# A change to a kernel

A Trainium2 kernel in Tile. Each change is traced through the code before it is run; then its result is given, and at the end why.

## The inputs

From the reference program:

~~~python
D_MODEL = 1024
BATCH = 1
SEQ = 1024
DEPTH = 1
CHUNK = 64
Q_BLOCK = 128
PLE_DIM = 256
GDN_HEADS = 4
GDN_DK = 128
GDN_DV = 128
GDN_CONV = 4
MLA_HEADS = 4
MLA_NOPE = 128
MLA_ROPE = 64
MLA_V = 128
MLA_Q_LORA = 384
MLA_KV_LORA = 256
ROPE_THETA = 10000.0
D_FF = 2816
FFN_CONV = 3
ALPHA = (2.0 * DEPTH) ** 0.25
BETA = (8.0 * DEPTH) ** -0.25
NORM_EPS = 1e-6
GDN_QK = GDN_HEADS * GDN_DK
GDN_VW = GDN_HEADS * GDN_DV
D_IN = 2 * GDN_QK + 2 * GDN_VW + 2 * GDN_HEADS + MLA_Q_LORA + MLA_KV_LORA + MLA_ROPE
D_MIX = GDN_VW + MLA_HEADS * MLA_V
kernel_name = "hybrid_gdn_mla_convffn_deepnorm"
_drawn_inputs = setup_inputs
def setup_inputs(seed: int = 0) -> dict:
    key = jax.random.key(seed)
    ks = jax.random.split(key, 24)
    f32 = jnp.float32
    L = DEPTH
    def nrm(k, shape, scale):
        return jax.random.normal(k, shape, f32) * scale
    dt = jnp.exp(jax.random.uniform(ks[5], (L, GDN_HEADS), f32, math.log(1e-3), math.log(1e-1)))
    return {
        "x": nrm(ks[0], (BATCH, SEQ, D_MODEL), 1.0),
        "p": nrm(ks[1], (L, BATCH, SEQ, PLE_DIM), 1.0),
        "w_in": nrm(ks[2], (L, D_MODEL, D_IN), D_MODEL ** -0.5),
        "gdn_conv_w": nrm(ks[3], (L, GDN_CONV, 2 * GDN_QK + GDN_VW), GDN_CONV ** -0.5),
        "gdn_a_log": jnp.log(jax.random.uniform(ks[4], (L, GDN_HEADS), f32, 1.0, 16.0)),
        "gdn_dt_bias": dt + jnp.log(-jnp.expm1(-dt)),
        "gdn_norm_g": 1.0 + nrm(ks[6], (L, GDN_DV), 0.02),
        "mla_q_norm_g": 1.0 + nrm(ks[7], (L, MLA_Q_LORA), 0.02),
        "mla_w_q_up": nrm(ks[8], (L, MLA_Q_LORA, MLA_HEADS * (MLA_NOPE + MLA_ROPE)), MLA_Q_LORA ** -0.5),
        "mla_kv_norm_g": 1.0 + nrm(ks[9], (L, MLA_KV_LORA), 0.02),
        "mla_w_kv_up": nrm(ks[10], (L, MLA_KV_LORA, MLA_HEADS * (MLA_NOPE + MLA_V)), MLA_KV_LORA ** -0.5),
        "w_out": nrm(ks[11], (L, D_MIX, D_MODEL), BETA * D_MIX ** -0.5),
        "ln1_g": 1.0 + nrm(ks[12], (L, D_MODEL), 0.02),
        "ln1_b": nrm(ks[13], (L, D_MODEL), 0.02),
        "ffn_w_up": nrm(ks[14], (L, D_MODEL, 2 * D_FF), D_MODEL ** -0.5),
        "ffn_conv_w": nrm(ks[15], (L, FFN_CONV, 2 * D_FF), FFN_CONV ** -0.5),
        "ffn_conv_b": nrm(ks[16], (L, 2 * D_FF), 0.01),
        "ffn_w_down": nrm(ks[17], (L, D_FF, D_MODEL), BETA * D_FF ** -0.5),
        "ple_w_gate": nrm(ks[18], (L, D_MODEL, D_MODEL), D_MODEL ** -0.5),
        "ple_b_gate": nrm(ks[19], (L, D_MODEL), 0.01),
        "ple_w_proj": nrm(ks[20], (L, PLE_DIM, D_MODEL), BETA * PLE_DIM ** -0.5),
        "ln2_g": 1.0 + nrm(ks[21], (L, D_MODEL), 0.02),
        "ln2_b": nrm(ks[22], (L, D_MODEL), 0.02),
    }
def setup_inputs(seed=0):
    import zlib
    import numpy as np
    out = dict(_drawn_inputs(seed))
    spreads = {}
    factors = {'gdn_a_log': 2.87,
     'gdn_norm_g': 39.16,
     'mla_q_norm_g': 8.0,
     'mla_kv_norm_g': 8.0,
     'ln1_g': 2.844,
     'ln1_b': 2.722,
     'ffn_conv_b': 8.0,
     'ple_b_gate': 200.0,
     'ln2_g': 20.707,
     'ln2_b': 21.331}
    for name, (base, spread) in spreads.items():
        noise = np.random.default_rng([zlib.crc32(name.encode()), seed]).standard_normal(out[name].shape)
        drawn = base * np.exp(spread * noise) if base else spread * noise
        out[name] = __import__('jax').numpy.asarray(drawn.astype(out[name].dtype))
    for name, factor in factors.items():
        out[name] = (out[name] * factor).astype(out[name].dtype)
    return out
~~~

## The kernel

This version passes the check below. Parts that the changes do not touch are left out, as marked.

~~~python
from contextlib import ExitStack
import numpy as np
import concourse.bass as bass
import concourse.tile as tile
from concourse import mybir
from concourse._compat import with_exitstack
F32 = mybir.dt.float32
F32R = mybir.dt.float32r
I32 = mybir.dt.int32
AF = mybir.ActivationFunctionType
ALU = mybir.AluOpType
AX = mybir.AxisListType
P = 128
SEQ = 1024
D = 1024
NH = 4
NTB = SEQ // P
NKT = D // P
D_FF = 2816
NFT = D_FF // P
O_Z = 1536
O_A = 2048
O_CQ = 2056
O_CKV = 2440
O_KR = 2696
ALPHA = 2.0 ** 0.25
EPS = 1e-6
BIG = 2.0 ** 100
SCALE = 192.0 ** -0.5
GROUP = 2
def _constants():
    i = np.arange(P)
    ident = np.eye(P, dtype=np.float32)
    utri = (i[:, None] <= i[None, :]).astype(np.float32)
    trist = (i[:, None] > i[None, :]).astype(np.float32)
    mask = np.where(i[None, :] <= i[:, None], 0.0, -BIG).astype(np.float32)
    ones = np.ones((P, P), np.float32)
    mats = np.concatenate([ident, utri, trist, ones, mask], axis=1)
    inv = (10000.0 ** (-np.arange(0, 64, 2, dtype=np.float64) / 64.0)).astype(np.float32)
    ang = np.arange(SEQ, dtype=np.float32)[None, :] * inv[:, None]
    cos = np.cos(ang.astype(np.float64)).astype(np.float32)
    sin = np.sin(ang.astype(np.float64)).astype(np.float32)
    rope = np.stack([np.tile(cos, (4, 1)), np.tile(sin, (4, 1))])
    return np.ascontiguousarray(mats), np.ascontiguousarray(rope)
@with_exitstack
def hybrid_block_kernel(
    ctx: ExitStack,
    tc: tile.TileContext,
    x, p, w_in, gdn_conv_w, gdn_a_log, gdn_dt_bias, gdn_norm_g, mla_q_norm_g, mla_w_q_up,
    mla_kv_norm_g, mla_w_kv_up, w_out, ln1_g, ln1_b, ffn_w_up, ffn_conv_w, ffn_conv_b,
    ffn_w_down, ple_w_gate, ple_b_gate, ple_w_proj, ln2_g, ln2_b, c_mats, c_rope, out,
):
    nc = tc.nc
    xf, pf, of = x[0], p[0, 0], out[0]
    cpool = ctx.enter_context(tc.tile_pool(name="cpool", bufs=1))
    sb = ctx.enter_context(tc.tile_pool(name="sb", bufs=1))
    tiny = ctx.enter_context(tc.tile_pool(name="tiny", bufs=2))
    psum = ctx.enter_context(tc.tile_pool(name="psum", bufs=2, space=bass.MemoryType.PSUM))
    BUFS = {"s": 46, "gt": 14, "gp": 10, "raw": 3, "whi": 3, "wlo": 3}
    def sbuf(tag, shape, name, dt=F32):
        return sb.tile(shape, dt, tag=tag, bufs=BUFS[tag], name=name)
    def S(name, shape=None, dt=F32):
        return sbuf("s", shape or [P, 512], name, dt)
    def SR(name, shape=None):
        return S(name, shape, F32R)
    def H(name, shape=None, dt=F32):
        return sbuf("gt", shape or [P, 512], name, dt)
    def HR(name, shape=None):
        return H(name, shape, F32R)
    def A(name):
        return psum.tile([P, 1024], F32, tag="A", name=name)
    def B(name, shape=None):
        return psum.tile(shape or [P, 512], F32, tag="B", name=name)
    def G(name, shape=None):
        return psum.tile(shape or [P, 512], F32, tag="G", name=name)
    def T(name, n, dt=F32):
        return tiny.tile([P, n], dt, tag=name, name=name)
    def f32(ap):
        return ap.bitcast(F32)
    def split_w(src, shape, name):
        raw = sbuf("raw", shape, f"{name}_raw")
        if not isinstance(src, (list, tuple)):
            src = [(raw, src)]
        else:
            src = [(f(raw), s) for f, s in src]
        for d, s in src:
            nc.sync.dma_start(out=d, in_=s)
        hi = sbuf("whi", shape, f"{name}_hi", F32R)
        lo = sbuf("wlo", shape, f"{name}_lo", F32R)
        nc.scalar.copy(hi, raw)
        nc.vector.tensor_sub(lo, raw, f32(hi))
        return hi, lo
    def split(hi, lo, src):
        nc.scalar.copy(hi, src)
        nc.vector.tensor_sub(lo, src, f32(hi))
    def mm3(outs, nk, w_hi, w_lo, r_hi, r_lo):
        for i, o in enumerate(outs):
            for w, r, n in ((w_hi, r_hi, 0), (w_lo, r_hi, 1), (w_hi, r_lo, 2)):
                for k in range(nk):
                    nc.tensor.matmul(o, w(k), r(k, i), start=n == 0 and k == 0, stop=n == 2 and k == nk - 1)
    def rsqrt(y, v, n):
        t = T(f"rs_t{n}", n, I32)
        a = T(f"rs_a{n}", n)
        nc.vector.tensor_single_scalar(t, v.bitcast(I32), 1, op=ALU.logical_shift_right)
        nc.vector.tensor_scalar(y.bitcast(I32), t, -1.0, float(0x5F3759DF), op0=ALU.mult, op1=ALU.add)
        for _ in range(3):
            nc.vector.tensor_mul(a, v, y)
            nc.vector.scalar_tensor_tensor(a, a, -0.5, y, op0=ALU.mult, op1=ALU.mult)
            nc.vector.scalar_tensor_tensor(y, a, 1.5, y, op0=ALU.add, op1=ALU.mult)
    mats = cpool.tile([P, 5, P], F32, name="mats")
    nc.sync.dma_start(out=mats, in_=c_mats.rearrange("p (m c) -> p m c", c=P))
    ident, utri, trist, ones = (mats[:, i] for i in range(4))
    matr = cpool.tile([P, 3, P], F32R, name="matr")
    nc.vector.tensor_copy(matr[:, 0], ident)
    nc.vector.tensor_copy(matr[:, 1], utri)
    nc.vector.tensor_copy(matr[:, 2], mats[:, 4])
    identr, utrir, maskr = (matr[:, i] for i in range(3))
    gab = cpool.tile([P, 8], F32, name="gab")
    nc.gpsimd.dma_start(out=gab[:, 0:4], in_=gdn_dt_bias.partition_broadcast(P).rearrange("p o h -> p (o h)"))
    nc.gpsimd.dma_start(out=gab[:, 4:8], in_=gdn_a_log.partition_broadcast(P).rearrange("p o h -> p (o h)"))
    junk = cpool.tile([P, P], F32, name="junk")
    eps_t = cpool.tile([P, 1], F32, name="eps_t")
    nc.vector.memset(eps_t, EPS)
    xh = [[None, None] for _ in range(NKT)]
    xl = [[None, None] for _ in range(NKT)]
    xr = []
    for t in range(NTB):
        y = sbuf("gp", [P, 1024], f"xr{t}")
        nc.sync.dma_start(out=y, in_=xf[t * P:(t + 1) * P])
        xr.append(y)
    for hf in range(2):
        for k in range(NKT):
            ps = (B, G)[k % 2](f"xT{hf}{k}")
            for t in range(4):
                nc.tensor.transpose(ps[:, t * P:(t + 1) * P], xr[hf * 4 + t][:, k * P:(k + 1) * P], ident)
            xh[k][hf], xl[k][hf] = SR(f"xh{k}{hf}"), SR(f"xl{k}{hf}")
            split(xh[k][hf], xl[k][hf], ps)
    w_in_v = w_in[0].rearrange("(k p) f -> p k f", p=P)
    def project(name, cols, m=P):
        src = []
        at = 0
        for c0, n in cols:
            src.append((lambda raw, at=at, n=n: raw[:, :, at:at + n], w_in_v[:, :, c0:c0 + n]))
            at += n
        hi, lo = split_w(src, [P, NKT, m], name)
        ps = A(name)
        mm3([ps[0:m, 0:512], ps[0:m, 512:1024]], NKT, lambda k: hi[:, k], lambda k: lo[:, k],
            lambda k, i: xh[k][i], lambda k, i: xl[k][i])
        return ps
    def conv_taps(dst, ps, taps, width):
        for i in range(1, width):
            for hf in range(2):
                lo_t = i if hf == 0 else 0
                d = dst[hf][:, lo_t:512]
                s = ps[:, hf * 512 + lo_t - i:hf * 512 + 512 - i]
                nc.vector.scalar_tensor_tensor(d, s, taps[i], d, op0=ALU.mult, op1=ALU.add)
# ... lines 157 to 163 left out
    vec1 = cpool.tile([P, 54], F32, name="vec1")
    nc.vector.tensor_copy(vec1, pv)
    ps = project("w_rab", [(O_KR, 64), (O_A, 8)], 72)
    krr = [S("krr0", [64, 512]), S("krr1", [64, 512])]
    abT = [S("abT0", [8, 512]), S("abT1", [8, 512])]
    for hf in range(2):
# ... lines 170 to 175 left out
    gs = cpool.tile([P, 8, NTB, NH], F32, name="gs")
    beta, nbe, egc, erev, etot, rq, g_t, tmp32 = (gs[:, i] for i in range(8))
# ... lines 178 to 201 left out
    g_hi = cpool.tile([P, NTB, NH], F32R, name="g_hi")
    g_lo = cpool.tile([P, NTB, NH], F32R, name="g_lo")
# ... lines 204 to 217 left out
    def qkv_tile(f, name):
        ps = project(name, [(f * P, P)])
        y = [S(f"{name}_0"), S(f"{name}_1")]
        taps = [vec1[:, (3 - i) * 12 + f:(3 - i) * 12 + f + 1] for i in range(4)]
        for hf in range(2):
            nc.scalar.activation(y[hf], ps[:, hf * 512:hf * 512 + 512], AF.Identity, scale=taps[0])
        conv_taps(y, ps, taps, 4)
        for hf in range(2):
            nc.scalar.activation(y[hf], y[hf], AF.Silu)
        return y
    def heads(ap):
        return ap.rearrange("p (h c) -> p h c", c=P)
    def bc(col):
        return col.unsqueeze(2).broadcast_to([P, NH, P])
    def sumsq(dst, ps):
        for h in range(NH):
            nc.scalar.activation(junk, ps[:, h * P:(h + 1) * P], AF.Square, accum_out=dst[:, h:h + 1])
# ... lines 235 to 259 left out
        hf, c = t // 4, slice((t % 4) * P, (t % 4 + 1) * P)
        ps = G(f"kt_ps{t}")
        for h in range(NH):
            nc.tensor.transpose(ps[:, hs[h]], kt[h][hf][:, c], ident)
        ss, rk = T("k_ss", NH), T("k_rk", NH)
# ... lines 265 to 268 left out
        nc.vector.tensor_tensor(heads(kn), heads(ps), bc(rk), op=ALU.mult)
# ... lines 270 to 310 left out
    def inverse(t, PS):
# ... lines 312 to 344 left out
        nc.vector.tensor_copy(u[0:64, :, 64:128], pu2)
        nc.gpsimd.memset(u[32:64, :, 0:32], 0.0)
        nc.gpsimd.memset(u[96:128, :, 64:96], 0.0)
        nc.gpsimd.memset(u[64:128, :, 0:64], 0.0)
        yield
    for t in range(0, NTB, 2):
        for _ in zip(inverse(t, B), inverse(t + 1, G)):
            pass
# ... lines 353 to 358 left out
        ps = project(f"z{h}", [(O_Z + h * P, P)])
        for hf in range(2):
# ... lines 361 to 365 left out
    def load_chunk(name, a, t):
        y = H(f"{name}{t}")
        nc.sync.dma_start(out=heads(y), in_=qv_v[a, :, :, t * P:(t + 1) * P])
        return y
    def before(t):
        kk = kl[t][:, 0]
# ... lines 372 to 375 left out
        for h in range(NH):
            nc.tensor.matmul(qk[:, hs[h]], kk[:, hs[h]], qc[:, hs[h]], start=True, stop=True)
        nc.vector.tensor_mul(et, qk, et)
        qp = B(f"qt_ps{t}")
        for h in range(NH):
            nc.tensor.transpose(qp[:, hs[h]], qc[:, hs[h]], ident)
        ss, rr = T("q_ss", NH), T("q_rr", NH)
        sumsq(ss, qp)
        nc.vector.tensor_scalar_add(ss, ss, EPS)
        rsqrt(rr, ss, NH)
        nc.vector.tensor_scalar_mul(rq[:, t], rr, P ** -0.5)
        vc = load_chunk("vc", 0, t)
        vp = B(f"v_ps{t}")
        for h in range(NH):
            nc.tensor.transpose(vp[:, hs[h]], vc[:, hs[h]], ident)
        r = H(f"r{t}")
        nc.vector.tensor_tensor(heads(r), heads(vp), bc(beta[:, t]), op=ALU.mult)
        kd = H(f"kdc{t}")
        nc.sync.dma_start(out=kd, in_=kd_d[t])
        return qc, et, r, kd
    def step(t, state, r, kd):
        kk, u = kl[t][:, 0], kl[t][:, 1]
        if state is not None:
# ... lines 399 to 401 left out
            for h in range(NH):
                nc.vector.scalar_tensor_tensor(r[:, hs[h]], ks[:, hs[h]], nbe[:, t, h:h + 1], r[:, hs[h]], op0=ALU.mult, op1=ALU.add)
        vnp = G(f"vn_ps{t}")
        for h in range(NH):
            nc.tensor.matmul(vnp[:, hs[h]], u[:, hs[h]], r[:, hs[h]], start=True, stop=True)
        vn = H(f"vn{t}")
        nc.scalar.copy(vn, vnp)
        if t == NTB - 1:
            return vn, None
        sps = G(f"s_ps{t}")
        for h in range(NH):
            nc.tensor.matmul(sps[:, hs[h]], kd[:, hs[h]], vn[:, hs[h]], start=True, stop=True)
        new = H(f"state{t}")
        if state is None:
            nc.vector.tensor_copy(new, sps)
        else:
            for h in range(NH):
                nc.vector.scalar_tensor_tensor(new[:, hs[h]], state[:, hs[h]], etot[:, t, h:h + 1], sps[:, hs[h]], op0=ALU.mult, op1=ALU.add)
        return vn, new
    def after(t, state, qc, et, vn):
        o = H(f"o{t}")
        if state is not None:
# ... lines 424 to 426 left out
            for h in range(NH):
                nc.scalar.mul(o[:, hs[h]], o1[:, hs[h]], egc[:, t, h:h + 1])
        o2 = G(f"o2_ps{t}")
        for h in range(NH):
            nc.tensor.matmul(o2[:, hs[h]], et[:, hs[h]], vn[:, hs[h]], start=True, stop=True)
        if state is not None:
            nc.vector.tensor_add(o, o2, o)
        else:
            nc.vector.tensor_copy(o, o2)
        ms, f1, f2 = T("o_ms", NH), T("o_f1", NH), T("o_f2", NH)
        sumsq(ms, o)
        nc.vector.tensor_mul(f1, ms, rq[:, t])
        nc.vector.scalar_tensor_tensor(f1, f1, 1.0 / P, rq[:, t], op0=ALU.mult, op1=ALU.mult)
        nc.vector.tensor_scalar_add(f1, f1, EPS)
        rsqrt(f2, f1, NH)
        nc.vector.tensor_mul(f2, f2, rq[:, t])
        nc.vector.tensor_tensor(heads(o), heads(o), bc(f2), op=ALU.mult)
        return o
    def mix_out(t, o):
        op = B(f"oT_ps{t}")
        for h in range(NH):
            nc.tensor.transpose(op[:, hs[h]], o[:, hs[h]], ident)
        zc = load_chunk("zc", 2, t)
        nc.vector.scalar_tensor_tensor(zc, op, vec1[:, 48:49], zc, op0=ALU.mult, op1=ALU.mult)
        nc.sync.dma_start(out=mix_d[t // 4, :, :, (t % 4) * P:(t % 4 + 1) * P], in_=heads(zc))
    ready, stepped, outs = {}, {}, {}
    states = [None]
    def scan(t):
        if t < NTB:
            qc, et, r, kd = ready.pop(t)
            vn, new = step(t, states[-1], r, kd)
            stepped[t] = (states[-1], qc, et, vn)
            states.append(new)
        if t - 1 in stepped:
            outs[t - 1] = after(t - 1, *stepped.pop(t - 1))
        if t + 2 < NTB:
            ready[t + 2] = before(t + 2)
        if t - 2 in outs:
            mix_out(t - 2, outs.pop(t - 2))
    ready[0], ready[1] = before(0), before(1)
    def compress(name, col, n):
        raws, tot = [], None
        for f in range(n):
            ps = project(f"{name}{f}", [(col + f * P, P)])
            raw, sq = [], []
            for hf in range(2):
                c = slice(hf * 512, hf * 512 + 512)
                y, q2 = S(f"{name}{f}_{hf}"), S(f"{name}q{f}_{hf}")
                nc.vector.tensor_copy(y, ps[:, c])
                nc.scalar.activation(q2, ps[:, c], AF.Square)
                if tot is not None:
                    nc.gpsimd.tensor_tensor(tot[hf], tot[hf], q2, op=ALU.add)
                raw.append(y)
                sq.append(q2)
            raws.append(raw)
            tot = tot or sq
            yield raws, tot
    def compress_norm(name, n, gcol, raws, tot):
        hi, lo = [[None, None] for _ in range(n)], [[None, None] for _ in range(n)]
        ssp = A(f"{name}_ss")
        for hf in range(2):
            ss = ssp[:, hf * 512:hf * 512 + 512]
            nc.tensor.matmul(ss, ones, tot[hf], start=True, stop=True)
            rs = tot[hf]
            nc.scalar.activation(rs, ss, AF.Sqrt, scale=1.0 / (n * P), bias=eps_t)
            nc.vector.reciprocal(rs, rs)
            for f in range(n):
                y = raws[f][hf]
                nc.vector.scalar_tensor_tensor(y, y, vec1[:, gcol + f:gcol + f + 1], rs, op0=ALU.mult, op1=ALU.mult)
                hi[f][hf], lo[f][hf] = SR(f"{name}h{f}_{hf}"), SR(f"{name}l{f}_{hf}")
                split(hi[f][hf], lo[f][hf], y)
        return hi, lo
    for got in compress("ckv", O_CKV, 2):
        pass
    scan(0)
    ckh, ckl = compress_norm("ckv", 2, 52, *got)
    for f, got in enumerate(compress("cq", O_CQ, 3)):
# ... lines 504 to 507 left out
    for hf in range(2):
        for lst, i in ((cos, 0), (sin, 1)):
            y = S(f"rope{i}{hf}")
            nc.sync.dma_start(out=y, in_=c_rope[i, :, hf * 512:hf * 512 + 512])
            lst.append(y)
    k_hh, k_ll = [], []
    for hf in range(2):
# ... lines 515 to 520 left out
        nc.vector.tensor_add(c1[32:64], c1[32:64], c2[32:64])
        hh, ll = SR(f"k_hh{hf}"), SR(f"k_ll{hf}", [64, 512])
        split(hh[0:64], ll, c1)
        nc.sync.dma_start(out=f32(hh[64:128]), in_=f32(hh[0:64]))
        k_hh.append(hh)
        k_ll.append(ll)
    wq_v = mla_w_q_up[0].rearrange("(k p) (h c) -> p k h c", p=P, c=192)
    rps = []
    for i in range(2):
        hi, lo = split_w([(lambda raw, k=k: raw[:, k].rearrange("p (h c) -> p h c", c=32), wq_v[:, k, :, 128 + 32 * i:160 + 32 * i]) for k in range(3)],
                         [P, 3, P], f"wqr{i}")
        ps = A(f"qr{i}")
        mm3([ps[:, 0:512], ps[:, 512:1024]], 3, lambda k: hi[:, k], lambda k: lo[:, k],
            lambda k, i_: cqh[k][i_], lambda k, i_: cql[k][i_])
        rps.append(ps)
    q_rot = [[None, None] for _ in range(NH)]
    for hf in range(2):
# ... lines 538 to 543 left out
        nc.vector.tensor_sub(m[0], m[0], m[1])
        nc.vector.tensor_add(m[2], m[2], m[3])
        for h in range(NH):
            q_rot[h][hf] = SR(f"q_rot{h}_{hf}")
        for i in range(2):
            hi, lo = SR(f"qrh{i}{hf}"), SR(f"qrl{i}{hf}")
            split(hi, lo, m[2 * i])
            for h in range(NH):
                nc.sync.dma_start(out=f32(q_rot[h][hf][32 * i:32 * i + 32]), in_=f32(hi[32 * h:32 * h + 32]))
                nc.sync.dma_start(out=f32(q_rot[h][hf][64 + 32 * i:96 + 32 * i]), in_=f32(lo[32 * h:32 * h + 32]))
    wkv_v = mla_w_kv_up[0].rearrange("(k p) (h c) -> p k h c", p=P, c=256)
    mm_d = tc.dram_tile([NH, P, 2, 512], F32, name="mm_d")
    values, keys, queries = {}, {}, {}
    def value_pair(h):
        wh, wl = split_w([(lambda raw, k=k: raw[:, k].rearrange("p (h c) -> p h c", c=P), wkv_v[:, k, h:h + 2, 128:256]) for k in range(2)],
                         [P, 2, 256], f"wv{h}")
        values[h // 2] = []
        for t2 in range(NTB // 2):
            if t2 % 2 == 0:
                pa = A(f"v_{h}_{t2}").rearrange("p (a b c) -> p a b c", b=2, c=256)
            ps = pa[:, t2 % 2]
            for tt in range(2):
                t = 2 * t2 + tt
                c = slice((t % 4) * P, (t % 4 + 1) * P)
                mm3([ps[:, tt]], 2, lambda k: ckh[k][t // 4][:, c], lambda k: ckl[k][t // 4][:, c],
                    lambda k, i: wh[:, k], lambda k, i: wl[:, k])
            v = sbuf("gp", [P, 2, 2, 256], f"v{h}_{t2}", F32R)
            split(v[:, 0], v[:, 1], ps)
            values[h // 2].append(v)
    def up(name, src, nk, chi, clo):
        hi, lo = split_w(src, [P, nk, P], f"w{name}")
        ps = A(name)
        mm3([ps[:, 0:512], ps[:, 512:1024]], nk, lambda k: hi[:, k], lambda k: lo[:, k],
            lambda k, i: chi[k][i], lambda k, i: clo[k][i])
        oh, ol = [], []
        for hf in range(2):
            a, b = SR(f"{name}h{hf}"), SR(f"{name}l{hf}")
            split(a, b, ps[:, hf * 512:hf * 512 + 512])
            oh.append(a)
            ol.append(b)
        return oh, ol
    def head_in(h):
        keys[h] = up(f"kn{h}", wkv_v[:, :, h, 0:128], 2, ckh, ckl)
        queries[h] = up(f"qn{h}", wq_v[:, :, h, 0:128], 3, cqh, cql)
    def scores(h, qq):
        (knh, knl), (qnh, qnl) = keys[h], queries[h]
        prob = []
        for qb in (2 * qq, 2 * qq + 1):
            nk = (qb + 1) * P
            qs = slice((qb % 4) * P, (qb % 4 + 1) * P)
            hf = qb // 4
            ps = A(f"s{h}_{qb}")
            for b in range((nk + 511) // 512):
                n = max(256, min(512, nk - 512 * b))
                o_ = ps[:, b * 512:b * 512 + n]
                nc.tensor.matmul(o_, qnh[hf][:, qs], knh[b][:, 0:n], start=True, stop=False)
# ... lines 600 to 602 left out
                nc.tensor.matmul(o_, q_rot[h][hf][0:64, qs], k_ll[b][:, 0:n], start=False, stop=True)
            nc.vector.memset(ps[0:64, nk - 64:nk], -3.0e38)
            mx = T("mx", 1)
            nc.vector.tensor_reduce(mx, ps[:, 0:nk], axis=AX.X, op=ALU.max)
            nc.vector.tensor_scalar_mul(mx, mx, -SCALE)
            sm, rinv = T("sm", 1), T("rinv", 1)
            y = sbuf("gp", [P, 1024], f"p{h}_{qb}")
            nc.scalar.activation(y[:, 0:nk], ps[:, 0:nk], AF.Exp, bias=mx, scale=SCALE, accum_out=sm)
            nc.vector.reciprocal(rinv, sm)
            nc.vector.tensor_scalar_mul(y[:, 0:nk], y[:, 0:nk], rinv)
            prob.append(y)
        return prob
    def attend(h, qq, prob):
        pts = []
        for j2 in range(qq + 1):
            pt = G(f"pt{h}_{qq}_{j2}", [P, 2, 256])
            for jj in range(2):
                j = 2 * j2 + jj
                for qi in range(2):
                    d = pt[:, jj, qi * P:(qi + 1) * P]
                    if j > 2 * qq + qi:
                        nc.vector.memset(d, 0.0)
                    else:
                        nc.tensor.transpose(d, prob[qi][:, j * P:(j + 1) * P], ident)
            a, b = HR(f"pth{h}_{qq}_{j2}", [P, 2, 256]), HR(f"ptl{h}_{qq}_{j2}", [P, 2, 256])
            split(a, b, pt)
            pts.append((a, b))
        v = values[h // 2]
        vs = slice((h % 2) * P, (h % 2 + 1) * P)
        ov = B(f"ov{h}_{qq}", [P, 256])
        mm3([ov], 2 * qq + 2, lambda j: v[j // 2][:, 0, j % 2, vs], lambda j: v[j // 2][:, 1, j % 2, vs],
            lambda j, i: pts[j // 2][0][:, j % 2], lambda j, i: pts[j // 2][1][:, j % 2])
        y = H(f"ovs{h}_{qq}", [P, 256])
        nc.scalar.copy(y, ov)
        nc.sync.dma_start(out=mm_d[h, :, qq // 2, (qq % 2) * 256:(qq % 2) * 256 + 256], in_=y)
    value_pair(0)
# ... lines 639 to 641 left out
    for h in range(NH):
        for qq in range(NTB // 2):
            prob = scores(h, qq)
            if h == 0:
# ... lines 646 to 648 left out
            todo = (h, qq, prob)
            if qq == 1 and h < NH - 1:
                if h % 2 == 1:
                    value_pair(h + 1)
                head_in(h + 1)
    attend(*todo)
    def broadcast_row(name, src):
        y = [S(f"{name}0"), S(f"{name}1")]
        for i in range(2):
            nc.sync.dma_start(out=y[i], in_=src[:, i * 512:i * 512 + 512].partition_broadcast(P).rearrange("p o c -> p (o c)"))
        return y
    def split_wide(name, src, k2):
        raw = sbuf("raw", [P, 2, 512], f"{name}_raw")
        nc.sync.dma_start(out=raw, in_=src)
        res = []
        for i in range(2):
            a, b = SR(f"{name}h{i}"), SR(f"{name}l{i}")
            split(a, b, raw[:, i])
            res.append((a, b))
        return res
    def layer_norm(r, g, b):
        st, mv, v, rs = T("ln_st", 12), T("ln_mv", 2), T("ln_v", 1), T("ln_rs", 1)
        for i in range(2):
            nc.vector.bn_stats(st[:, 6 * i:6 * i + 6], r[i])
        nc.vector.bn_aggr(mv, st)
        nc.vector.tensor_scalar_add(v, mv[:, 1:2], EPS)
        rsqrt(rs, v, 1)
        for i in range(2):
            nc.vector.tensor_scalar(r[i], r[i], mv[:, 0:1], rs, op0=ALU.subtract, op1=ALU.mult)
            nc.gpsimd.tensor_tensor(r[i], r[i], g[i], op=ALU.mult)
            nc.vector.tensor_add(r[i], r[i], b[i])
    w_out_v = w_out[0].rearrange("(k p) c -> p k c", p=P)
    wo = [[None, None] for _ in range(NKT)]
    for dh in range(2):
        for k2 in range(NKT // 2):
            res = split_wide(f"wo{dh}{k2}", w_out_v[:, 2 * k2:2 * k2 + 2, dh * 512:dh * 512 + 512], k2)
            for i in range(2):
                wo[2 * k2 + i][dh] = res[i]
    g1, b1 = broadcast_row("g1", ln1_g), broadcast_row("b1", ln1_b)
    hT_h = [[None, None] for _ in range(NKT)]
    hT_l = [[None, None] for _ in range(NKT)]
    acc = []
    for t in range(NTB):
        hf, c = t // 4, slice((t % 4) * P, (t % 4 + 1) * P)
        mh, ml = split_w([(lambda raw: raw[:, 0:NH], mix_d[hf, :, :, c]),
                          (lambda raw: raw[:, NH:], mm_d[:, :, hf, c].rearrange("h p c -> p h c"))],
                         [P, NKT, P], f"mix{t}")
        xr = sbuf("raw", [P, 1024], f"xres{t}")
        nc.sync.dma_start(out=xr, in_=xf[t * P:(t + 1) * P])
        rt = sbuf("gp", [P, 2, 512], f"h{t}")
        r = [rt[:, 0], rt[:, 1]]
        for dh in range(2):
            ps = B(f"mixp{t}{dh}")
            mm3([ps], NKT, lambda k: mh[:, k], lambda k: ml[:, k],
                lambda k, i: wo[k][dh][0], lambda k, i: wo[k][dh][1])
            nc.vector.scalar_tensor_tensor(r[dh], xr[:, dh * 512:dh * 512 + 512], ALPHA, ps, op0=ALU.mult, op1=ALU.add)
        layer_norm(r, g1, b1)
        acc.append(r)
    for hf in range(2):
        for k in range(NKT):
            ps = G(f"hT{hf}{k}")
            for t in range(4):
                nc.tensor.transpose(ps[:, t * P:(t + 1) * P], acc[hf * 4 + t][k // 4][:, (k % 4) * P:(k % 4 + 1) * P], ident)
            hT_h[k][hf], hT_l[k][hf] = SR(f"hTh{k}{hf}"), SR(f"hTl{k}{hf}")
            split(hT_h[k][hf], hT_l[k][hf], ps)
    pT = [[None, None] for _ in range(2)]
    for hf in range(2):
        pr = sbuf("raw", [P, 4, 256], f"pr{hf}")
        nc.sync.dma_start(out=pr, in_=pf[hf * 512:hf * 512 + 512].rearrange("(t p) c -> p t c", p=P))
        for k in range(2):
            ps = B(f"pT{hf}{k}")
            for t in range(4):
                nc.tensor.transpose(ps[:, t * P:(t + 1) * P], pr[:, t, k * P:(k + 1) * P], ident)
            a, b = HR(f"pTh{hf}{k}"), HR(f"pTl{hf}{k}")
            split(a, b, ps)
            pT[k][hf] = (a, b)
    w_gate_v = ple_w_gate[0].rearrange("(k p) c -> p k c", p=P)
    w_proj_v = ple_w_proj[0].rearrange("(k p) c -> p k c", p=P)
    bg = broadcast_row("bg", ple_b_gate)
    for cq4 in range(4):
        c0 = cq4 * 256
        dh, cs = c0 // 512, slice(c0 % 512, c0 % 512 + 256)
        wpr, wph, wpl = S(f"wpr{cq4}", [P, 2, 256]), SR(f"wph{cq4}", [P, 2, 256]), SR(f"wpl{cq4}", [P, 2, 256])
        nc.sync.dma_start(out=wpr, in_=w_proj_v[:, :, c0:c0 + 256])
        split(wph, wpl, wpr)
        wg = [split_w(w_gate_v[:, 4 * i:4 * i + 4, c0:c0 + 256], [P, 4, 256], f"wg{cq4}{i}") for i in range(2)]
        for t in range(NTB):
            c, hf = slice((t % 4) * P, (t % 4 + 1) * P), t // 4
            gp = B(f"gp{cq4}{t}", [P, 256])
            mm3([gp], NKT, lambda k: hT_h[k][hf][:, c], lambda k: hT_l[k][hf][:, c],
                lambda k, i: wg[k // 4][0][:, k % 4], lambda k, i: wg[k // 4][1][:, k % 4])
            pp = G(f"pp{cq4}{t}", [P, 256])
            mm3([pp], 2, lambda k: pT[k][hf][0][:, c], lambda k: pT[k][hf][1][:, c],
                lambda k, i: wph[:, k], lambda k, i: wpl[:, k])
            y = S(f"gt{cq4}{t}", [P, 256])
            nc.vector.tensor_add(y, gp, bg[dh][:, cs])
            nc.scalar.activation(y, y, AF.Sigmoid)
            nc.vector.tensor_mul(y, pp, y)
            nc.vector.scalar_tensor_tensor(acc[t][dh][:, cs], acc[t][dh][:, cs], ALPHA, y, op0=ALU.mult, op1=ALU.add)
    vec2 = cpool.tile([P, 2 * 88], F32, name="vec2")
    cw_v = ffn_conv_w[0].rearrange("t (f p) -> t f p", p=P)
    cb_v = ffn_conv_b[0].rearrange("(f p) -> f p", p=P)
    for i, srcs in enumerate(((cw_v[0], cw_v[1]), (cw_v[2], cb_v))):
        rows2 = S(f"rows2{i}", [88, P])
        for j, s in enumerate(srcs):
            nc.sync.dma_start(out=rows2[44 * j:44 * j + 44], in_=s)
        pv = B(f"pv2{i}", [P, 88])
        nc.tensor.transpose(pv, rows2, ident[0:88, 0:88])
        nc.vector.tensor_copy(vec2[:, 88 * i:88 * i + 88], pv)
    w_up_v = ffn_w_up[0].rearrange("(k p) f -> p k f", p=P)
    def up_tile(f, name):
        hi, lo = split_w(w_up_v[:, :, f * P:(f + 1) * P], [P, NKT, P], name)
        ps = A(name)
        mm3([ps[:, 0:512], ps[:, 512:1024]], NKT, lambda k: hi[:, k], lambda k: lo[:, k],
            lambda k, i: hT_h[k][i], lambda k, i: hT_l[k][i])
        y = [S(f"{name}_0"), S(f"{name}_1")]
        taps = [vec2[:, (2 - i) * 44 + f:(2 - i) * 44 + f + 1] for i in range(3)]
        for hf in range(2):
            nc.scalar.activation(y[hf], ps[:, hf * 512:hf * 512 + 512], AF.Identity, scale=taps[0], bias=vec2[:, 132 + f:133 + f])
        conv_taps(y, ps, taps, 3)
        return y
    def down(group, gT, wd, last):
        for t in range(NTB):
            c, hf = slice((t % 4) * P, (t % 4 + 1) * P), t // 4
            for dh in range(2):
                ps = (B, G)[dh](f"dn{group}_{t}{dh}")
                mm3([ps], len(gT), lambda k: gT[k][hf][0][:, c], lambda k: gT[k][hf][1][:, c],
                    lambda k, i: wd[k][dh][0], lambda k, i: wd[k][dh][1])
                nc.vector.tensor_add(acc[t][dh], ps, acc[t][dh])
            if last:
                layer_norm(acc[t], g2, b2)
                for dh in range(2):
                    nc.sync.dma_start(out=of[t * P:(t + 1) * P, dh * 512:dh * 512 + 512], in_=acc[t][dh])
    g2 = b2 = None
    gT, wd = [], []
    for f in range(NFT):
        gate = up_tile(f, f"fg{f}")
        up_ = up_tile(NFT + f, f"fu{f}")
        parts = []
        for hf in range(2):
            nc.scalar.activation(gate[hf], gate[hf], AF.Silu)
            nc.vector.tensor_mul(up_[hf], up_[hf], gate[hf])
            a, b = HR(f"gTh{f}_{hf}"), HR(f"gTl{f}_{hf}")
            split(a, b, up_[hf])
            parts.append((a, b))
        gT.append(parts)
        wd.append(split_wide(f"wd{f}", ffn_w_down[0][f * P:(f + 1) * P, :].rearrange("p (h c) -> p h c", c=512), 0))
        last = f == NFT - 1
        if last:
                    g2, b2 = broadcast_row("g2", ln2_g), broadcast_row("b2", ln2_b)
        if len(gT) == GROUP or last:
            down(f, gT, wd, last)
            gT, wd = [], []
_INS = ["x", "p", "w_in", "gdn_conv_w", "gdn_a_log", "gdn_dt_bias", "gdn_norm_g", "mla_q_norm_g", "mla_w_q_up",
        "mla_kv_norm_g", "mla_w_kv_up", "w_out", "ln1_g", "ln1_b", "ffn_w_up", "ffn_conv_w", "ffn_conv_b",
        "ffn_w_down", "ple_w_gate", "ple_b_gate", "ple_w_proj", "ln2_g", "ln2_b"]
_OUTS = [((1, 1024, 1024), "float32")]
def kernel(**inputs):
# ... lines 807 to 812 left out
    for name, a in given + [("c_mats", mats), ("c_rope", rope)]:
        arrays[f"in_{name}_dram"] = a
        args.append(nc.dram_tensor(f"in_{name}_dram", a.shape, mybir.dt.from_np(a.dtype), kind="ExternalInput").ap())
    for i, (shape, dtype) in enumerate(_OUTS):
        dt = mybir.dt.from_np(np.dtype(dtype))
        args.append(nc.dram_tensor(f"out_{i}_dram", shape, dt, kind="ExternalOutput").ap())
    with tile.TileContext(nc) as tc:
        hybrid_block_kernel(tc, *args)
    r = _run(nc, [arrays], core_ids=[0])
    got = tuple(r.results[0][f"out_{i}_dram"] for i in range(len(_OUTS)))
    return got[0]
~~~

## The check

Each version is built for the chip and then run in the instruction-level simulator with its race detector on. The run must end, and the outputs must be finite and agree with the reference within bounds. A version can fail by a data race, a semaphore race, a deadlock, NaN or inf, wrong values, a read of memory that it has not written, or a refusal by the build. The simulator fills memory that was never written with NaN and refuses most reads of bytes that still belong to an earlier tile. Tile gives a tile its slot at its first write; tiles of one tag take their slots in the order in which the code first writes them, while other ready work may be reordered; a deadlock over slots is found when the kernel is built. The race detector takes semaphore waits and drains, with what follows from them, as order. Queue order serves between TensorE's matmuls and transposes, except in the row-tile case below; on another engine it does not order a compute instruction's write after an earlier compute instruction's read, whatever the distance. It also counts as data races, when nothing orders them, two engines on one PSUM bank and 32-partition quadrant, reads included; two matmuls from different row tiles of one tiling mode into one bank and quadrant; and two Pool instructions in which different Q7 cores both read or both write the same 16 partitions, the cores being counted from each operand's start partition. A wait on an engine's compute instruction covers its earlier compute instructions. Most reads of SBUF or PSUM bytes last written under another tensor's name are refused, padding included.

## Change 1, to the kernel above

~~~diff
--- before.py
+++ after.py
@@ -28,6 +28,7 @@
 BIG = 2.0 ** 100
 SCALE = 192.0 ** -0.5
 GROUP = 2
+LAST = 4
 def _constants():
     i = np.arange(P)
     ident = np.eye(P, dtype=np.float32)
@@ -56,7 +57,7 @@
     sb = ctx.enter_context(tc.tile_pool(name="sb", bufs=1))
     tiny = ctx.enter_context(tc.tile_pool(name="tiny", bufs=2))
     psum = ctx.enter_context(tc.tile_pool(name="psum", bufs=2, space=bass.MemoryType.PSUM))
-    BUFS = {"s": 46, "gt": 14, "gp": 10, "raw": 3, "whi": 3, "wlo": 3}
+    BUFS = {"s": 45, "gt": 16, "gp": 10, "raw": 3, "whi": 3, "wlo": 3}
     def sbuf(tag, shape, name, dt=F32):
         return sb.tile(shape, dt, tag=tag, bufs=BUFS[tag], name=name)
     def S(name, shape=None, dt=F32):
@@ -77,7 +78,7 @@
         return tiny.tile([P, n], dt, tag=name, name=name)
     def f32(ap):
         return ap.bitcast(F32)
-    def split_w(src, shape, name):
+    def split_w(src, shape, name, sub=None):
         raw = sbuf("raw", shape, f"{name}_raw")
         if not isinstance(src, (list, tuple)):
             src = [(raw, src)]
@@ -87,12 +88,11 @@
             nc.sync.dma_start(out=d, in_=s)
         hi = sbuf("whi", shape, f"{name}_hi", F32R)
         lo = sbuf("wlo", shape, f"{name}_lo", F32R)
-        nc.scalar.copy(hi, raw)
-        nc.vector.tensor_sub(lo, raw, f32(hi))
+        split(hi, lo, raw, sub)
         return hi, lo
-    def split(hi, lo, src):
+    def split(hi, lo, src, sub=None):
         nc.scalar.copy(hi, src)
-        nc.vector.tensor_sub(lo, src, f32(hi))
+        (sub or nc.vector).tensor_tensor(lo, src, f32(hi), op=ALU.subtract)
     def mm3(outs, nk, w_hi, w_lo, r_hi, r_lo):
         for i, o in enumerate(outs):
             for w, r, n in ((w_hi, r_hi, 0), (w_lo, r_hi, 1), (w_hi, r_lo, 2)):
@@ -379,11 +379,9 @@
         qp = B(f"qt_ps{t}")
         for h in range(NH):
             nc.tensor.transpose(qp[:, hs[h]], qc[:, hs[h]], ident)
-        ss, rr = T("q_ss", NH), T("q_rr", NH)
+        ss = T("q_ss", NH)
         sumsq(ss, qp)
-        nc.vector.tensor_scalar_add(ss, ss, EPS)
-        rsqrt(rr, ss, NH)
-        nc.vector.tensor_scalar_mul(rq[:, t], rr, P ** -0.5)
+        nc.vector.tensor_scalar(rq[:, t], ss, EPS, P * EPS, op0=ALU.add, op1=ALU.mult)
         vc = load_chunk("vc", 0, t)
         vp = B(f"v_ps{t}")
         for h in range(NH):
@@ -435,12 +433,9 @@
             nc.vector.tensor_copy(o, o2)
         ms, f1, f2 = T("o_ms", NH), T("o_f1", NH), T("o_f2", NH)
         sumsq(ms, o)
-        nc.vector.tensor_mul(f1, ms, rq[:, t])
-        nc.vector.scalar_tensor_tensor(f1, f1, 1.0 / P, rq[:, t], op0=ALU.mult, op1=ALU.mult)
-        nc.vector.tensor_scalar_add(f1, f1, EPS)
+        nc.vector.scalar_tensor_tensor(f1, ms, 1.0 / P, rq[:, t], op0=ALU.mult, op1=ALU.add)
         rsqrt(f2, f1, NH)
-        nc.vector.tensor_mul(f2, f2, rq[:, t])
-        nc.vector.tensor_tensor(heads(o), heads(o), bc(f2), op=ALU.mult)
+        nc.gpsimd.tensor_tensor(heads(o), heads(o), bc(f2), op=ALU.mult)
         return o
     def mix_out(t, o):
         op = B(f"oT_ps{t}")
@@ -472,7 +467,7 @@
             for hf in range(2):
                 c = slice(hf * 512, hf * 512 + 512)
                 y, q2 = S(f"{name}{f}_{hf}"), S(f"{name}q{f}_{hf}")
-                nc.vector.tensor_copy(y, ps[:, c])
+                nc.scalar.copy(y, ps[:, c])
                 nc.scalar.activation(q2, ps[:, c], AF.Square)
                 if tot is not None:
                     nc.gpsimd.tensor_tensor(tot[hf], tot[hf], q2, op=ALU.add)
@@ -494,7 +489,7 @@
                 y = raws[f][hf]
                 nc.vector.scalar_tensor_tensor(y, y, vec1[:, gcol + f:gcol + f + 1], rs, op0=ALU.mult, op1=ALU.mult)
                 hi[f][hf], lo[f][hf] = SR(f"{name}h{f}_{hf}"), SR(f"{name}l{f}_{hf}")
-                split(hi[f][hf], lo[f][hf], y)
+                split(hi[f][hf], lo[f][hf], y, nc.gpsimd)
         return hi, lo
     for got in compress("ckv", O_CKV, 2):
         pass
@@ -528,7 +523,7 @@
     rps = []
     for i in range(2):
         hi, lo = split_w([(lambda raw, k=k: raw[:, k].rearrange("p (h c) -> p h c", c=32), wq_v[:, k, :, 128 + 32 * i:160 + 32 * i]) for k in range(3)],
-                         [P, 3, P], f"wqr{i}")
+                         [P, 3, P], f"wqr{i}", nc.gpsimd)
         ps = A(f"qr{i}")
         mm3([ps[:, 0:512], ps[:, 512:1024]], 3, lambda k: hi[:, k], lambda k: lo[:, k],
             lambda k, i_: cqh[k][i_], lambda k, i_: cql[k][i_])
@@ -547,7 +542,7 @@
             q_rot[h][hf] = SR(f"q_rot{h}_{hf}")
         for i in range(2):
             hi, lo = SR(f"qrh{i}{hf}"), SR(f"qrl{i}{hf}")
-            split(hi, lo, m[2 * i])
+            split(hi, lo, m[2 * i], nc.gpsimd)
             for h in range(NH):
                 nc.sync.dma_start(out=f32(q_rot[h][hf][32 * i:32 * i + 32]), in_=f32(hi[32 * h:32 * h + 32]))
                 nc.sync.dma_start(out=f32(q_rot[h][hf][64 + 32 * i:96 + 32 * i]), in_=f32(lo[32 * h:32 * h + 32]))
@@ -556,7 +551,7 @@
     values, keys, queries = {}, {}, {}
     def value_pair(h):
         wh, wl = split_w([(lambda raw, k=k: raw[:, k].rearrange("p (h c) -> p h c", c=P), wkv_v[:, k, h:h + 2, 128:256]) for k in range(2)],
-                         [P, 2, 256], f"wv{h}")
+                         [P, 2, 256], f"wv{h}", nc.gpsimd)
         values[h // 2] = []
         for t2 in range(NTB // 2):
             if t2 % 2 == 0:
@@ -571,7 +566,7 @@
             split(v[:, 0], v[:, 1], ps)
             values[h // 2].append(v)
     def up(name, src, nk, chi, clo):
-        hi, lo = split_w(src, [P, nk, P], f"w{name}")
+        hi, lo = split_w(src, [P, nk, P], f"w{name}", nc.gpsimd)
         ps = A(name)
         mm3([ps[:, 0:512], ps[:, 512:1024]], nk, lambda k: hi[:, k], lambda k: lo[:, k],
             lambda k, i: chi[k][i], lambda k, i: clo[k][i])
@@ -652,39 +647,40 @@
                     value_pair(h + 1)
                 head_in(h + 1)
     attend(*todo)
-    def broadcast_row(name, src):
-        y = [S(f"{name}0"), S(f"{name}1")]
-        for i in range(2):
-            nc.sync.dma_start(out=y[i], in_=src[:, i * 512:i * 512 + 512].partition_broadcast(P).rearrange("p o c -> p (o c)"))
+    def broadcast_row(name, src, tag):
+        y = sbuf(tag, [P, 2, 512], name)
+        nc.sync.dma_start(out=y, in_=src.rearrange("o (h c) -> o h c", c=512).partition_broadcast(P).rearrange("p o h c -> p (o h) c"))
         return y
-    def split_wide(name, src, k2):
+    def split_wide(name, src, tag):
         raw = sbuf("raw", [P, 2, 512], f"{name}_raw")
         nc.sync.dma_start(out=raw, in_=src)
-        res = []
+        if tag == "s":
+            parts = [(SR(f"{name}h{i}"), SR(f"{name}l{i}")) for i in range(2)]
+        else:
+            hi, lo = sbuf(tag, [P, 2, 512], f"{name}h", F32R), sbuf(tag, [P, 2, 512], f"{name}l", F32R)
+            parts = [(hi[:, i], lo[:, i]) for i in range(2)]
         for i in range(2):
-            a, b = SR(f"{name}h{i}"), SR(f"{name}l{i}")
-            split(a, b, raw[:, i])
-            res.append((a, b))
-        return res
-    def layer_norm(r, g, b):
-        st, mv, v, rs = T("ln_st", 12), T("ln_mv", 2), T("ln_v", 1), T("ln_rs", 1)
+            split(*parts[i], raw[:, i])
+        return parts
+    def layer_norm(r, g, b, mul):
+        st, mv, v, rs, nm = T("ln_st", 12), T("ln_mv", 2), T("ln_v", 1), T("ln_rs", 1), T("ln_nm", 1)
         for i in range(2):
-            nc.vector.bn_stats(st[:, 6 * i:6 * i + 6], r[i])
+            nc.vector.bn_stats(st[:, 6 * i:6 * i + 6], r[:, i])
         nc.vector.bn_aggr(mv, st)
         nc.vector.tensor_scalar_add(v, mv[:, 1:2], EPS)
         rsqrt(rs, v, 1)
-        for i in range(2):
-            nc.vector.tensor_scalar(r[i], r[i], mv[:, 0:1], rs, op0=ALU.subtract, op1=ALU.mult)
-            nc.gpsimd.tensor_tensor(r[i], r[i], g[i], op=ALU.mult)
-            nc.vector.tensor_add(r[i], r[i], b[i])
+        nc.vector.scalar_tensor_tensor(nm, mv[:, 0:1], -1.0, rs, op0=ALU.mult, op1=ALU.mult)
+        nc.scalar.activation(r, r, AF.Identity, scale=rs, bias=nm)
+        mul.tensor_tensor(r, r, g, op=ALU.mult)
+        nc.vector.tensor_add(r, r, b)
     w_out_v = w_out[0].rearrange("(k p) c -> p k c", p=P)
     wo = [[None, None] for _ in range(NKT)]
     for dh in range(2):
         for k2 in range(NKT // 2):
-            res = split_wide(f"wo{dh}{k2}", w_out_v[:, 2 * k2:2 * k2 + 2, dh * 512:dh * 512 + 512], k2)
+            res = split_wide(f"wo{dh}{k2}", w_out_v[:, 2 * k2:2 * k2 + 2, dh * 512:dh * 512 + 512], "s")
             for i in range(2):
                 wo[2 * k2 + i][dh] = res[i]
-    g1, b1 = broadcast_row("g1", ln1_g), broadcast_row("b1", ln1_b)
+    g1, b1 = broadcast_row("g1", ln1_g, "gp"), broadcast_row("b1", ln1_b, "gp")
     hT_h = [[None, None] for _ in range(NKT)]
     hT_l = [[None, None] for _ in range(NKT)]
     acc = []
@@ -702,13 +698,13 @@
             mm3([ps], NKT, lambda k: mh[:, k], lambda k: ml[:, k],
                 lambda k, i: wo[k][dh][0], lambda k, i: wo[k][dh][1])
             nc.vector.scalar_tensor_tensor(r[dh], xr[:, dh * 512:dh * 512 + 512], ALPHA, ps, op0=ALU.mult, op1=ALU.add)
-        layer_norm(r, g1, b1)
-        acc.append(r)
+        layer_norm(rt, g1, b1, nc.gpsimd)
+        acc.append(rt)
     for hf in range(2):
         for k in range(NKT):
             ps = G(f"hT{hf}{k}")
             for t in range(4):
-                nc.tensor.transpose(ps[:, t * P:(t + 1) * P], acc[hf * 4 + t][k // 4][:, (k % 4) * P:(k % 4 + 1) * P], ident)
+                nc.tensor.transpose(ps[:, t * P:(t + 1) * P], acc[hf * 4 + t][:, k // 4, (k % 4) * P:(k % 4 + 1) * P], ident)
             hT_h[k][hf], hT_l[k][hf] = SR(f"hTh{k}{hf}"), SR(f"hTl{k}{hf}")
             split(hT_h[k][hf], hT_l[k][hf], ps)
     pT = [[None, None] for _ in range(2)]
@@ -724,7 +720,7 @@
             pT[k][hf] = (a, b)
     w_gate_v = ple_w_gate[0].rearrange("(k p) c -> p k c", p=P)
     w_proj_v = ple_w_proj[0].rearrange("(k p) c -> p k c", p=P)
-    bg = broadcast_row("bg", ple_b_gate)
+    bg = broadcast_row("bg", ple_b_gate, "gp")
     for cq4 in range(4):
         c0 = cq4 * 256
         dh, cs = c0 // 512, slice(c0 % 512, c0 % 512 + 256)
@@ -741,10 +737,10 @@
             mm3([pp], 2, lambda k: pT[k][hf][0][:, c], lambda k: pT[k][hf][1][:, c],
                 lambda k, i: wph[:, k], lambda k, i: wpl[:, k])
             y = S(f"gt{cq4}{t}", [P, 256])
-            nc.vector.tensor_add(y, gp, bg[dh][:, cs])
+            nc.vector.tensor_add(y, gp, bg[:, dh, cs])
             nc.scalar.activation(y, y, AF.Sigmoid)
             nc.vector.tensor_mul(y, pp, y)
-            nc.vector.scalar_tensor_tensor(acc[t][dh][:, cs], acc[t][dh][:, cs], ALPHA, y, op0=ALU.mult, op1=ALU.add)
+            nc.vector.scalar_tensor_tensor(acc[t][:, dh, cs], acc[t][:, dh, cs], ALPHA, y, op0=ALU.mult, op1=ALU.add)
     vec2 = cpool.tile([P, 2 * 88], F32, name="vec2")
     cw_v = ffn_conv_w[0].rearrange("t (f p) -> t f p", p=P)
     cb_v = ffn_conv_b[0].rearrange("(f p) -> f p", p=P)
@@ -774,11 +770,10 @@
                 ps = (B, G)[dh](f"dn{group}_{t}{dh}")
                 mm3([ps], len(gT), lambda k: gT[k][hf][0][:, c], lambda k: gT[k][hf][1][:, c],
                     lambda k, i: wd[k][dh][0], lambda k, i: wd[k][dh][1])
-                nc.vector.tensor_add(acc[t][dh], ps, acc[t][dh])
+                nc.vector.tensor_add(acc[t][:, dh], ps, acc[t][:, dh])
             if last:
-                layer_norm(acc[t], g2, b2)
-                for dh in range(2):
-                    nc.sync.dma_start(out=of[t * P:(t + 1) * P, dh * 512:dh * 512 + 512], in_=acc[t][dh])
+                layer_norm(acc[t], g2, b2, nc.gpsimd if t < NTB - 2 else nc.vector)
+                nc.sync.dma_start(out=of[t * P:(t + 1) * P], in_=acc[t].rearrange("p h c -> p (h c)"))
     g2 = b2 = None
     gT, wd = [], []
     for f in range(NFT):
@@ -792,11 +787,12 @@
             split(a, b, up_[hf])
             parts.append((a, b))
         gT.append(parts)
-        wd.append(split_wide(f"wd{f}", ffn_w_down[0][f * P:(f + 1) * P, :].rearrange("p (h c) -> p h c", c=512), 0))
+        src = ffn_w_down[0][f * P:(f + 1) * P, :].rearrange("p (h c) -> p h c", c=512)
+        wd.append(split_wide(f"wd{f}", src, "gp" if f == NFT - LAST else "s"))
         last = f == NFT - 1
         if last:
-                    g2, b2 = broadcast_row("g2", ln2_g), broadcast_row("b2", ln2_b)
-        if len(gT) == GROUP or last:
+            g2, b2 = broadcast_row("g2", ln2_g, "raw"), broadcast_row("b2", ln2_b, "raw")
+        if last or f < NFT - LAST and len(gT) == GROUP:
             down(f, gT, wd, last)
             gT, wd = [], []
 _INS = ["x", "p", "w_in", "gdn_conv_w", "gdn_a_log", "gdn_dt_bias", "gdn_norm_g", "mla_q_norm_g", "mla_w_q_up",
~~~

### Trace

1. Hunks in order.
 - `LAST = 4` is new. `BUFS`: tag `s` goes 46 to 45 and `gt` 14 to 16 (2 KiB slots).
 - `split_w` and `split` take an optional engine for the subtraction into `lo`.
 - `before`: `q_rr` goes, and `rq[:, t]` gets another meaning.
 - `after`: a shorter norm, with the last multiply on Pool.
 - `compress`: the copy into `y` moves to ScalarE. `compress_norm`, `wqr`, `qrh/qrl`, `wv` and `up` weights subtract on Pool.
 - `broadcast_row` and `split_wide` take a tag: g1, b1, bg in `gp`; g2, b2 in `raw`; one `wd` pair in `gp`.
 - `layer_norm` works on whole [P,2,512] tiles, and `acc` holds tiles.
 - `down`: whole-row store; the last group has four f.

2. Query norm algebra. The old factor is q = P^-0.5 * rsqrt(ss+EPS), and the output is o*q*rsqrt(ms*q*q/P + EPS). Dividing by q inside gives o*rsqrt(ms/P + EPS/q²), with EPS/q² = EPS*P*(ss+EPS). The new line `nc.vector.tensor_scalar(rq[:, t], ss, EPS, P * EPS, op0=ALU.add, op1=ALU.mult)` writes exactly that, and `f1` adds ms/P. The printed readers of `rq` are only those in `after`. Same value.

3. Pool operands. Does any subtraction given to `nc.gpsimd` read PSUM? In `compress_norm` the source is `y` (SBUF). In `wqr`, `wv` and `up` it is `raw`. For `qrh` it is `m[2 * i]`, whose creation is left out; the in-place `nc.vector.tensor_sub(m[0], m[0], m[1])` takes two inputs of the same family, and the Trainium skill (PSUM) says a VectorE instruction may take at most one PSUM tensor input, so m is in SBUF. `heads(o)`, `bc(f2)`, r and g are SBUF too. `split(v[:, 0], v[:, 1], ps)` and the split of `ps` in `up` keep VectorE. Legal.

4. Layer norm. `nm = -mean*rs`, then Identity with scale `rs` and bias `nm` gives (r-mean)*rs. `bn_stats` fills 12 columns of `st` in two calls, each on 512 elements. The in-place activation reads and writes the same addresses. Values hold.

5. Broadcast rows. `src.rearrange("o (h c) -> o h c", c=512)` is [1,2,512]; broadcast to P and regrouped it is [P,2,512], matching `y`. `bg[:, dh, cs]` is [P,256], matching `gp`.

6. Tag `gp` late: eight `acc` plus g1 and b1 is 10 of 10. bg waits for the last `layer_norm` to release g1; no `acc` allocation stands behind it. At f = 18, `wd18h` and `wd18l` need two: 8+2 = 10, with bg freed by the last PLE add. `raw`: g2 and b2 are written after the raw of wd21 and nothing follows in that tag. Both close.

7. FFN groups. f = 0..17 goes down in nine pairs; 18..21 stay together. `gt`: 4 tiles per f, 16 in all, against 16. `s`: hT 32, wd19 and wd20 8, gate and up of f=21 4, total 44 against 45. wd21 takes one free slot and then slots freed by the gate/up splits and the finished hT readers. No cycle here.

8. Space in bytes: s 92160, gt 32768, gp 40960, raw/whi/wlo 12288 each, total 202752. Printed cpool: 2560+1536+32+512+32+224+1024+128+128+704 = 6880. Tiny: about 20 tags of two 32-byte slots, roughly 1400. About 211000 against about 208 KiB usable (the Trainium skill, SBUF). It fits on the printed tiles, by less than one more 2 KiB slot; left-out lines could add tiles.

9. Tag `s` during MLA heads. ck 8, cq 12, q_rot 8, k_hh/k_ll 4, head 0 8: 40. `head_in(1)` after qq = 1 adds 8, while `queries[0]` half 0 (2 tiles) and `q_rot[0][0]` have had their last read: 48-3 = 45. It fits exactly.

10. Tag `s` at compression. xh and xl are 8*2*2 = 32 tiles, read by every `project` up to `cq2`. `krr0` and `krr1` are allocated at `w_rab`. Are they live here? Their writes and reads are in left-out lines. The printed parts show the RoPE key block (O_KR, 64 rows) projected only there, the rope tables loaded only after the cq loop, and the rotated `c1` split after that, so the unrotated key must survive from `w_rab` to then, and `krr` is the 64-row holder. After `compress_norm("ckv", 2, ...)` there are 8 more (f 2, hf 2, hi/lo). Held: 32+2+8 = 42.

11. ckv itself first: 4 raw and 2 tot give 40; the norm adds 2 and frees 1 per f, and frees tot per half. Peak 44. It passes under 45.

12. cq0: the first writes run `y0`, `q2_0`, `y1`, `q2_1`. `tot` is None at f = 0, so `tot = tot or sq` retains both q2, and `raw` retains both y. The slots go 43, 44, 45, 46. The old limit of 46 meets this exactly; with 45 the write `nc.scalar.activation(q2, ps[:, c], AF.Square)` for hf = 1 has no slot.

13. Can reordered work free one?
 - xh/xl: all are read by `cq2`. `ps = A(name)` has two slots; cq0 keeps one because its hf = 1 Square is still to read it. cq1 takes the other and its copies stand behind `q2_1` in tag `s`. cq2 therefore gets no A slot and xh/xl stay.
 - ck tiles: read by `value_pair` and `head_in`, whose matmuls also need A.
 - krr: its rotation needs the rope tiles, which are later first writes in tag `s`.
 - cq0 y: released in `compress_norm`, after cq2. cq0 q2 likewise, and the hf = 0 one is an accumulator for cq1.
 The scans use H, B, G and tiny tiles and release no `s` tile in the printed lines. The wait is a cycle.

14. Cross-check with cq1 in the passing code: its tiles would also exceed 46, but there cq0's A slot is free once its four tiles are written, so cq2's matmuls run ahead and release all 32 xh/xl. The lookahead that saves cq1 needs cq0 to finish; this confirms 46 as the threshold.

15. Weighing. Algebra, Pool operands, late slots and printed space close. The slot cycle at `cqq0_1` is independent of schedule, given that `krr` stays resident, which rests on the rope order rather than on printed reads. Forecast: the build finds a deadlock over tag `s` in the cq compression. The remaining doubt is the left-out use of `krr`.

Verdict before the run: it deadlocks (chance of passing: 20 in 100).

### Result

The version deadlocked.

~~~text
DeadlockException: Deadlock detected!
Tile cqq0_1_2841 (needed by I-2843, InstActivation from kernel.py::471) is waiting for a slot of tag 's' of pool 'sb' (bufs=45); all of that tag's slots are held by ckvh0_0_2759, ckvh0_1_2772, ckvh1_0_2764, ckvh1_1_2777, ckvl0_0_2760, ckvl0_1_2773, ckvl1_0_2765, ckvl1_1_2778, cq0_0_2836, cq0_1_2840, cqq0_0_2837, krr0_304, krr1_305, xh00_100, xh01_172, xh10_109, xh11_181, xh20_118, xh21_190, xh30_127, xh31_199, xh40_136, xh41_208, xh50_145, xh51_217, xh60_154, xh61_226, xh70_163, xh71_235, xl00_101, xl01_173, xl10_110, xl11_182, xl20_119, xl21_191, xl30_128, xl31_200, xl40_137, xl41_209, xl50_1 [cut]
Tile wv0_hi_3579 (needed by I-3581, InstTensorCopy from kernel.py::94) is waiting for a slot of tag 'whi' of pool 'sb' (bufs=3); all of that tag's slots are held by cq2_hi_3103, wqr0_hi_3449, wqr1_hi_3476.
Tile cq2_3107 (needed by I-3108, InstMatmult from kernel.py::100) is waiting for a slot of tag 'A' of pool 'psum' (bufs=2); all of that tag's slots are held by cq0_2787, cq1_2937.
Tile wkn1_raw_4029 (needed by I-4030, InstDMACopy from kernel.py::88) is waiting for a slot of tag 'raw' of pool 'sb' (bufs=3); all of that tag's slots are held by wkn0_raw_3750, wqn0_raw_3777, wv0_raw_3576.
If the tiles on a line above must be live at the same time, raise bufs= for their tag or give some of them another tag.
  line 815, in kernel: with tile.TileContext(nc) as tc:
~~~

## Trying a fix

Step 12 found it: `cqq0_1` lacks a slot under `bufs=45`; the printed holders include `krr0_304` and `krr1_305` before the cut. `cq2_3107` waits on `cq0_2787`, `cq1_2937`. Tag `s` must lose a resident; `gt` grew by two slots, exactly enough for `krr`, without more space.

~~~diff
--- before.py
+++ after.py
@@ -165,5 +165,5 @@
     nc.vector.tensor_copy(vec1, pv)
     ps = project("w_rab", [(O_KR, 64), (O_A, 8)], 72)
-    krr = [S("krr0", [64, 512]), S("krr1", [64, 512])]
+    krr = [H("krr0", [64, 512]), H("krr1", [64, 512])]
     abT = [S("abT0", [8, 512]), S("abT1", [8, 512])]
     for hf in range(2):
~~~

At cq0, tag `s` holds 32+8+4 = 44 of 45, so cq0 frees its A slot and cq2 can run. While `krr` lives, `gt` leaves 14 slots, the old limit; afterwards all 16 return for the last FFN group. Space is unchanged. The risk lies after the rotation: `head_in(1)` needs exactly 45 `s` slots where 46 existed, and left-out tiles could add one. Passing is likely. Chance of passing: 83 in 100.

The patched version passed the check.

The run confirms that tag `s` closes without `krr0` and `krr1`, and that `gt` has room for both; the patched version was not run on a chip. The patch cures the fault for the check, with all pool sizes kept. It gives up the two added `gt` slots until `krr` is released. When that happens rests on left-out lines, so the forecast's return to 16 was an inference.

## Why change 1 failed

The rule comes from the check: tiles of one tag are first written in code order. A tile's slot also stays taken until its last use. A write that finds no free slot only waits, as long as some release of that tag does not itself wait for that write; if every release does, the build deadlocks. In the original kernel the 46th slot protected these lines, because it let the last reader of cq0's PSUM tile run.

On a chip. The build stops while the instructions are being ordered, so no program exists and nothing reaches a chip.

The trace in hindsight. Steps 10 to 13 decided it. The result settles the open doubt about `krr0` and `krr1`, whose uses are left out: both are listed as holders. Step 3's inference about `m` and step 8's space total also rested on unprinted lines; the patched version keeps those operands and pool sizes and builds. It likewise keeps the 45 slots on which step 9 counted and the late `gp` and `gt` use.

To carry over. When a tag's `bufs` is cut even by one, count its live tiles at each peak in first-write order. Where a count exceeds the slots, check whether every release that could serve the waiting write itself waits for that write, through data or through the slots of any tag. Here the link was a PSUM slot whose last reader was the waiting write.
